# A change to a kernel

A Trainium2 kernel in raw Bass. Each change is traced through the code before it is run; then its result is given, and at the end why.

## The inputs

From the reference program:

~~~python
D_MODEL = 1024
BATCH = 1
SEQ = 2048
DEPTH = 1
DEC_BATCH = 8
DEC_SEQ = 4
PAST_LEN = 2048
PAGE_SIZE = 128
W_GROUP = D_MODEL // 4
D_MIX = 4 * W_GROUP
N_HEADS = 4
HEAD_DIM = W_GROUP // N_HEADS
N_IN_COLS = 9 * W_GROUP
CONV_A = 4
CONV_B = 3
RGLRU_C = 8.0
POOL_WINDOWS = (2, 4, 8, 16)
POOL_BUF = max(POOL_WINDOWS) - 1
POOL_GROUP = W_GROUP // len(POOL_WINDOWS)
D_FF = 4 * D_MODEL
Q_BLOCK = 128
SB_BIAS_INIT = -7.0
ALPHA = (2.0 * DEPTH) ** 0.25
BETA = (8.0 * DEPTH) ** -0.25
LN_EPS = 1e-5
kernel_name = "hybrid_parallel_heads_decode_step"
~~~

The reference program's inputs, by name, type and shape:

~~~text
x_prompt: float32 [1, 2048, 1024]
x_sample: float32 [8, 4, 1024]
cache_k: float32 [1, 160, 128, 4, 64]
cache_v: float32 [1, 160, 128, 4, 64]
state_rglru_h: float32 [1, 8, 256]
state_conv_a: float32 [1, 8, 3, 256]
state_conv_b: float32 [1, 8, 2, 256]
state_pool: float32 [1, 8, 15, 256]
page_table: int32 [8, 16]
ln_in_g: float32 [1024]
ln_in_b: float32 [1024]
w_in: float32 [1, 1024, 2304]
conv_a_w: float32 [1, 4, 256]
conv_a_b: float32 [1, 256]
lru_wa: float32 [1, 4, 64, 64]
lru_ba: float32 [1, 256]
lru_wx: float32 [1, 4, 64, 64]
lru_bx: float32 [1, 256]
lru_lambda: float32 [1, 256]
conv_b_w: float32 [1, 3, 256]
sb_bias: float32 [1, 4]
pool_w: float32 [1, 4, 64, 64]
pool_scale: float32 [1, 256]
w_out: float32 [1, 1024, 1024]
ln1_g: float32 [1, 1024]
ln1_b: float32 [1, 1024]
w_ff1: float32 [1, 1024, 4096]
w_ff2: float32 [1, 4096, 1024]
ln2_g: float32 [1, 1024]
ln2_b: float32 [1, 1024]
~~~

## The kernel

This version passes the check below. Parts that the changes do not touch are left out, as marked.

~~~python
from contextlib import ExitStack, contextmanager
import numpy as np
import concourse.bass as bass
from concourse import mybir
F32 = mybir.dt.float32
F32R = mybir.dt.float32r
I32 = mybir.dt.int32
ACT = mybir.ActivationFunctionType
ALU = mybir.AluOpType
P = 128
D = 1024
KT = D // P
SEQ = 2048
DECB, DECT = 8, 4
SMP = DECB * DECT
TOK = SEQ + SMP
BLK = 416
NB = TOK // BLK
ROW = 104
# ... lines 20 to 26 stand in the diff
NPG = 16
PAST = NPG * PAGE
QT = SEQ // P
CHW = 512
ALPHA = 2.0 ** 0.25
EPS = 1e-5
# ... lines 33 to 36 left out
ORDER = [(g, c) for g in (XA, GA, XB, GC, GB, XP, K, V, Q) for c in (0, 1)]
AT = {gc: n for n, gc in enumerate(ORDER)}
K0 = AT[K, 0]
PCW, PCB, PBA, PBX, PLAM, PBW, PSC, PINV, NPV = 0, 4, 5, 6, 7, 8, 11, 12, 13
# ... lines 41 to 52 stand in the diff
    return sum(-(-(m % QT + 1) // 4) for m in range(n))
def build(nc, x_all, w_all, pvec, lnp, rows2, gates_a, gates_x, poolw, sbh, sbr, masks, ident_d, ck, cv, ptab,
          st_h, st_a, st_b, st_p, y_out, kv_out, so_out):
    ctx = ExitStack()
    with ctx:
        def sb(name, shape, dt=F32, stack=ctx):
            return stack.enter_context(nc.sbuf_tensor(name, shape, dt))
        def sem(name):
            return ctx.enter_context(nc.semaphore(name))
        proj_d = nc.dram_tensor("proj_scratch", (NC_IN, P, TOK), F32, kind="Internal").ap()
        x1_d = nc.dram_tensor("x1_scratch", (KT, P, TOK), F32, kind="Internal").ap()
        y_d = nc.dram_tensor("mixed_scratch", (KT, P, TOK), F32, kind="Internal").ap()
        vn_d = nc.dram_tensor("vnew_scratch", (SMP, 2 * P), F32, kind="Internal").ap()
        PS = ctx.enter_context(nc.psum_tensor("PS", [P, 8, 512], F32))
        ident = sb("ident", [P, P])
        raw = sb("w_raw", [P, 2, KT * P])
        wh = sb("w_hi", [P, 2, KT * P], F32R)
        wl = sb("w_lo", [P, 2, KT * P], F32R)
        pv = sb("pv", [P, 2, NPV])
        ln_gb = sb("ln_gb", [P, 4, KT])
# ... lines 73 to 76 left out
        bn = sb("bn", [P, 4, 2, 6])
        mv = sb("mv", [P, 4, 2])
        var = sb("var", [P, 4])
        std = sb("std", [P, 4])
        rstd = sb("rstd", [P, 4])
        nmr = sb("nmr", [P, 4])
# ... lines 83 to 85 left out
        with ExitStack() as e1:
            xh = sb("x_hi", [P, KT, TOK], F32R, e1)
            xl = sb("x_lo", [P, KT, TOK], F32R, e1)
            with ExitStack() as e:
                xin = sb("xin", [P, NR, D], F32, e)
                nat1 = sb("nat1", [P, NR, D], F32, e)
# ... lines 92 to 111 left out
        with ExitStack() as e:
# ... lines 113 to 115 left out
            vN = sb("vN", [P, QT, P], F32, e)
            sP = sb("sP", [P, 2, SEQ], F32, e)
            nP = sb("nP", [P, 2, SEQ], F32, e)
            pP = sb("pP", [P, SEQ + 1], F32, e)
# ... lines 120 to 136 stand in the diff
        s_xin, s_t1st = sem("xin_in"), sem("x1_stored")
        s_ve, s_std, s_nmr = sem("var_made"), sem("std_made"), sem("nmr_made")
        s_nat = sem("tile_normalised")
        s_bt = sem("back_transposed")
        s_xh, s_xf, s_xl = sem("x_hi_made"), sem("x_full_made"), sem("x_lo_made")
# ... lines 142 to 166 left out
        s_yin, s_x1in = sem("y_in"), sem("x1_in")
        s_yh, s_yl = sem("y_hi_made"), sem("y_lo_made")
        s_step, s_oev, s_ft = sem("step_done"), sem("outproj_evacuated"), sem("forward_transposed")
        s_r, s_hh, s_hf, s_hl = sem("relu_made"), sem("h_hi_made"), sem("h_full_made"), sem("h_lo_made")
        s_fev = sem("mlp_evacuated")
        s_row, s_out, s_so = sem("row_scaled"), sem("y_stored"), sem("state_stored")
        s_rowfree = sem("nat3_free")
        def wait_apart(eng, sem, value):
            eng.wait_ge(sem, value)
            eng.nop(nofuse=True)
# ... lines 177 to 179 left out
            def up(self, ins):
                ins.then_inc(self.sem, 1)
                self.n += 1
            def sync(self):
                wait_apart(self.eng, self.sem, self.base + self.n)
            def op(self, ins):
                self.up(ins)
                self.sync()
            @contextmanager
            def loop(self, count, per):
                base, n = self.base, self.n
                with self.eng.Fori(0, count) as i:
                    self.base, self.n = base + n + i * per, 0
                    yield i
                    assert self.n == per, (self.n, per)
                self.base, self.n = base, n + count * per
        block = ctx.enter_context(nc.Block())
        @block.sync
        def _(sp):
# ... lines 199 to 202 left out
            def load_raw(slot, tile):
                sp.dma_start(raw[:, slot, :], w_all[bass.ds(tile, 1)].rearrange("o p n -> p (o n)")).then_inc(
                    s_raw[slot], 16)
# ... lines 206 to 281 left out
            with sp.Fori(0, DECB) as b:
                sp.wait_ge(s_vnuse, b + 1)
                sp.dma_start(vnew[:, :], vn_d[bass.ds(b * DECT, DECT)]).then_inc(s_vnin, 16)
                for c in range(4):
# ... lines 286 to 288 left out
                    for g in range(4):
                        sp.dma_start(vpg[:, c % 2, g, :], cv[bass.ds(ids[g], 1)].rearrange("o p n -> p (o n)")).then_inc(
                            s_vin[c % 2], 16)
            sp.wait_ge(s_yse, 4)
            for c in range(2):
                sp.dma_start(y_d[4 + c, :, SEQ:TOK], ycs[:, c, :]).then_inc(s_yst, 16)
# ... lines 295 to 298 left out
            with sp.Fori(0, 2) as hp:
                sp.wait_ge(s_pair, hp + 1)
                sp.dma_start(qT[:, :], proj_d[bass.ds(hp + AT[Q, 0], 1), :, 0:SEQ].rearrange("o p t -> p (o t)")).then_inc(s_qkv, 16)
                sp.dma_start(kT[:, :], kv_out[bass.ds(hp, 1), :, 0:SEQ].rearrange("o p t -> p (o t)")).then_inc(s_qkv, 16)
                sp.dma_start(vT[:, :], kv_out[bass.ds(hp + 2, 1), :, 0:SEQ].rearrange("o p t -> p (o t)")).then_inc(s_qkv, 16)
                sp.wait_ge(s_yc, hp * 32 + 32)
                sp.dma_start(y_d[bass.ds(hp + 4, 1), :, 0:SEQ].rearrange("o p t -> p (o t)"), ycT[:, :]).then_inc(s_ycs, 16)
# ... lines 306 to 325 stand in the diff
                        ins = pe.transpose(PS[:, 4 + k % 4, j * ROW:(j + 1) * ROW], nat[0:ROW, j, k * P:(k + 1) * P],
                                           ident[0:ROW, 0:ROW])
                    ins.then_inc(s_bt, 1)
            def step(slot, out, moving, first, last):
                for k in range(KT):
                    mh, ml = moving(k)
                    w_h, w_l = wh[:, slot, k * P:(k + 1) * P], wl[:, slot, k * P:(k + 1) * P]
                    pe.matmul(out, w_h, mh, start=(first and k == 0), stop=False)
                    pe.matmul(out, w_h, ml, start=False, stop=False)
                    ins = pe.matmul(out, w_l, mh, start=False, stop=(last and k == KT - 1))
                return ins
# ... lines 337 to 343 stand in the diff
                for u in range(2):
                    pe.wait_ge(s_wh, i * 2 + (u + 1))
                    pe.wait_ge(s_wl, i * 2 + (u + 1))
                    for b in range(NB):
                        pe.wait_ge(s_ev1, i * 10 + (5 * u + b + 1))
                        cols = slice(b * BLK, (b + 1) * BLK)
                        step(u, PS[:, b, 0:BLK], lambda k: (xh[:, k, cols], xl[:, k, cols]), True, True).then_inc(s_grp, 1)
            pe.wait_ge(s_const, CONST_ALL)
            pe.wait_ge(s_ev1, NB * NC_IN + NB)
            n = 0
            for c in range(2):
                for what in range(3):
                    pe.wait_ge(s_xc, 2 * c + (1 if what < 2 else 2))
                    src = mx[2] if what < 2 else mx[5]
                    for a in range(0, TOK, CHW):
# ... lines 359 to 361 left out
                        pe.matmul(PS[:, n % 4, 0:w], gsel[:, c, what, :], src[:, a:a + w], start=True, stop=True).then_inc(s_gps, 1)
# ... lines 363 to 367 left out
            for c in range(2):
                pe.transpose(PS[0:SMP, 6 + c, 0:P], kqs[:, 4 + c, :], ident[:, :]).then_inc(s_vnt, 1)
# ... lines 370 to 373 left out
            for b in range(DECB):
                for h in range(2):
                    ins = pe.matmul(PS[:, 5, 0:DECT], qsel(b, h), kqs[:, 2 + h, b * DECT:(b + 1) * DECT],
                                    start=(b == 0 and h == 0), stop=(b == DECB - 1 and h == 1))
            ins.then_inc(s_zn, 1)
            with pe.Fori(0, NPG // 4) as c:
                for b in range(DECB + 1):
                    if b < DECB:
                        pe.wait_ge(s_kin[b % 2], c * (64 * DECB // 2) + 64 * (b // 2 + 1))
                        pe.wait_ge(s_kte, c * DECB + (b + 1))
                        for h in range(2):
                            for g in range(4):
                                ins = pe.transpose(PS[:, 2 * (b % 2) + h, g * P:(g + 1) * P],
# ... lines 387 to 423 left out
            with pe.Fori(0, 2) as hp:
                pe.wait_ge(s_qkv, hp * 48 + 48)
                for g in range(4):
                    for j in range(4):
                        t = 4 * g + j
                        ins = pe.transpose(PS[:, 4 + g, j * P:(j + 1) * P], vT[:, t * P:(t + 1) * P], ident[:, :])
# ... lines 430 to 445 left out
                for n in range(2 * QT):
# ... lines 447 to 452 left out
                    groups = [list(range(a, min(a + 4, qt + 1))) for a in range(0, qt + 1, 4)]
                    def values(g, at):
                        pe.wait_ge(s_wt, hp * 80 + (at + 1))
                        for j, t in enumerate(groups[g]):
                            ins = pe.matmul(PS[HD * hl_:HD * hl_ + HD, 6 + n % 2, 0:P], vN[:, t, HD * hl_:HD * hl_ + HD],
                                            wtP[:, at % 2, j * P:(j + 1) * P], start=(t == 0), stop=(t == qt))
                        ins.then_inc(s_av, 1)
                    for g, ts in enumerate(groups):
                        if tg >= 2:
                            pe.wait_ge(s_wt, hp * 80 + (tg - 1))
                        for j, t in enumerate(ts):
                            ins = pe.transpose(PS[:, 4 + tg % 2, j * P:(j + 1) * P], sP[:, n % 2, t * P:(t + 1) * P], ident[:, :])
                        ins.then_inc(s_tr, 1)
                        if g:
                            values(g - 1, tg - 1)
                        tg += 1
# ... lines 469 to 518 stand in the diff
            def split_hi(slot, uses):
                act.wait_ge(s_raw[slot], uses * 16)
# ... lines 521 to 528 stand in the diff
            split_hi(0, 1)
            split_hi(1, 1)
            with act.Fori(0, NB) as b:
                act.wait_ge(s_ve, b + 1)
                act.activation(std[0:ROW, :], var[0:ROW, :], ACT.Sqrt).then_inc(s_std, 1)
                act.wait_ge(s_nmr, b + 1)
                for j in range(NR):
                    norm(xin[0:ROW, j, :], nat1[0:ROW, j, :], j, j)
                back_hi(b, 0, t1, lambda k: xh[:, k, bass.ds(b * BLK, BLK)])
                act.wait_ge(s_xf, b * KT + KT)
                act.dma_start(x1_d[:, :, bass.ds(b * BLK, BLK)].rearrange("k p t -> p k t"), t1[:, :, :]).then_inc(s_t1st, 16)
            act.sem_inc(s_ev1, 5)
            act.sem_inc(s_stg[0], 16)
            act.sem_inc(s_stg[1], 16)
            act.wait_ge(s_t1st, 16 * NB + 16)
            with act.Fori(0, NC_IN // 2) as i:
                for u in range(2):
                    act.wait_ge(s_stg[u], i * 16 + 16)
                    for b in range(NB):
                        act.wait_ge(s_grp, i * 10 + (5 * u + b + 1))
                        act.activation(stage[:, u, b * BLK:(b + 1) * BLK], PS[:, b, 0:BLK], ACT.Copy).then_inc(s_ev1, 1)
# ... lines 550 to 601 left out
            with act.Fori(0, 2) as hp:
# ... lines 603 to 606 left out
                def sig(n):
# ... lines 608 to 612 left out
                    for a in range(0, W, CHW):
# ... lines 614 to 617 left out
                        act.activation(nP[:, n % 2, a:a + w], PS[:, cc % 4, 0:w], ACT.Sigmoid, scale=-HD ** -0.5,
                                       bias=nbias_h[:, bass.ds(hp * 2 + hl_, 1)]).then_inc(s_sn, 1)
                        cc += 1
                sig(0)
                for n in range(2 * QT):
# ... lines 623 to 625 left out
                    for a in range(0, qt + 1, 4):
# ... lines 627 to 630 left out
                        act.activation(wtP[:, tg % 2, 0:w], PS[:, 4 + tg % 2, 0:w], ACT.Copy).then_inc(s_wt, 1)
                        tg += 1
            act.wait_ge(s_pair, 3)
            act.wait_ge(s_ycs, 48)
            act.wait_ge(s_yst, 32)
            for m in s_mst:
# ... lines 637 to 682 stand in the diff
            def split_lo(slot, n_hi):
                dve.wait_ge(s_wh, n_hi)
                dve.tensor_tensor(wl[:, slot, :], raw[:, slot, :], wh[:, slot, :].bitcast(F32), ALU.subtract).then_inc(s_wl, 1)
            def moments(srcs, width, seq):
                for j, src in enumerate(srcs):
                    for h in range(2):
                        ins = dve.bn_stats(bn[0:ROW, j, h, :], src[:, h * 512:(h + 1) * 512])
                own.up(ins)
                own.sync()
                for j in range(width):
                    ins = dve.bn_aggr(mv[0:ROW, j, :], bn[0:ROW, j, :, :])
                own.up(ins)
                own.sync()
                dve.tensor_scalar(var[0:ROW, 0:width], mv[0:ROW, 0:width, 1], EPS, None, ALU.add).then_inc(s_ve, 1)
                dve.wait_ge(s_std, seq + 1)
                own.up(dve.reciprocal(rstd[0:ROW, 0:width], std[0:ROW, 0:width]))
# ... lines 699 to 712 stand in the diff
            dve.memset(gsel[:, :, :, :], 0.0).then_inc(s_mzero, 1)
            dve.sem_inc(s_t1st, 16)
            dve.wait_ge(s_const, 32)
            split_lo(0, 1)
            split_lo(1, 2)
            with own.loop(NB, 3) as b:
                dve.wait_ge(s_xin, b * 16 + 16)
                moments([xin[0:ROW, j, :] for j in range(NR)], NR, b)
                dve.wait_ge(s_t1st, b * 16 + 16)
                cols = bass.ds(b * BLK, BLK)
                back_lo(b, 0, lambda k: t1[:, k, :], lambda k: xh[:, k, cols], lambda k: xl[:, k, cols], 0)
            with dve.Fori(0, NC_IN // 2) as i:
                for u in range(2):
                    dve.wait_ge(s_grp, i * 10 + (5 * u + 5))
                    split_lo(u, i * 2 + (u + 3))
            def op(ins):
                own.up(ins)
                own.sync()
# ... lines 731 to 838 left out
            for h in range(NH):
                rows = slice(HD * (h % 2), HD * (h % 2) + HD)
                a = (h // 2) * P + h * DECT
                dst = qbd[rows, a:a + DECB * 272].rearrange("p (b s) -> p b s", s=272)[:, :, 0:DECT]
# ... lines 843 to 853 left out
            for h in range(NH):
                rows = slice(HD * (h % 2), HD * (h % 2) + HD)
                src = PS[rows, 6 + h // 2, 0:DECB * 8].rearrange("p (b s) -> p b s", s=8)[:, :, DECT * (h % 2):DECT * (h % 2) + DECT]
# ... lines 857 to 861 left out
            dve.sem_inc(s_ycs, 16)
            dve.sem_inc(s_w, 1)
            with dve.Fori(0, 2) as hp:
# ... lines 865 to 871 left out
                for n in range(2 * QT):
# ... lines 873 to 875 left out
                    dve.tensor_tensor_scan(rev(pP[:, SEQ - W:SEQ]), rev(nP[:, n % 2, 0:W]), rev(nP[:, n % 2, 0:W]), 1.0,
                                           ALU.mult, ALU.bypass).then_inc(s_scan, 1)
                    dve.wait_ge(s_scan, hp * 32 + (n + 1))
                    dve.tensor_tensor(sP[:, n % 2, 0:W], sP[:, n % 2, 0:W], pP[:, SEQ - W + 1:SEQ + 1], ALU.mult).then_inc(s_w, 1)
                    if n >= 1:
                        result(n - 1)
                result(2 * QT - 1)
# ... lines 883 to 930 stand in the diff
            with pool.Fori(0, 2) as hp:
                for n in range(2 * QT):
                    W = (n % QT + 1) * P
                    wait_apart(pool, s_sn, hp * 80 + groups_until(n + 1))
                    for t, fill in ((sP, 0.0), (nP, 1.0)):
                        diag = t[:, n % 2, W - P:W]
                        ins = pool.affine_select(out=diag, in_=diag, compare_op=ALU.is_gt, fill=fill, base=0,
# ... lines 938 to 954 stand in the diff
def _channels(a):
    a = np.moveaxis(a, -1, 0)
    return np.ascontiguousarray(a.reshape((2, P) + a.shape[1:]))
def kernel(**inputs):
    import concourse.bacc as bacc
# ... lines 960 to 966 stand in the diff
    pvec = np.concatenate(per_channel, 1).reshape(2, P, NPV).transpose(1, 0, 2)
    lnp = np.stack([f[k].reshape(KT, P) for k in ("ln_in_g", "ln_in_b", "ln1_g", "ln1_b")]).transpose(2, 0, 1)
    rows2 = np.broadcast_to(np.stack([f["ln2_g"][0], f["ln2_b"][0]]), (P, 2, D))
    masks = np.zeros((P, DECT + 32), np.float32)
    masks[:, :DECT] = np.arange(DECT)[None] < (np.arange(P) % DECT)[:, None]
    for c in range(2):
        w = np.repeat(WINDOWS[2 * c:2 * c + 2], HD)[:, None]
        masks[:, DECT + 16 * c:DECT + 16 * c + 16] = 1.0 / np.minimum(w, np.arange(16)[None] + 1)
    n_pool = f["cache_k"].shape[1]
    arrays = {
        "x_all": np.concatenate([f["x_prompt"].reshape(SEQ, D), f["x_sample"].reshape(SMP, D)]),
        "w_all": w_all, "pvec": pvec, "lnp": lnp, "rows2": rows2,
        "gates_a": f["lru_wa"][0], "gates_x": f["lru_wx"][0], "poolw": f["pool_w"][0],
        "sbh": np.broadcast_to(f["sb_bias"][0], (P, NH)),
        "sbr": np.tile(np.repeat(f["sb_bias"][0], DECT), DECB)[:, None],
# ... lines 982 to 1010 left out
~~~

## The check

Each version is built for the chip and then run in the instruction-level simulator with its race detector on. The run must end, and the outputs must be finite and agree with the reference within bounds. A version can fail by a data race, a semaphore race, a deadlock, NaN or inf, wrong values, a read of memory that it has not written, or a refusal by the build. The simulator fills memory that was never written with NaN and refuses most reads of bytes that still belong to an earlier tile.

## Change 1, to the kernel above

~~~diff
--- before.py
+++ after.py
@@ -20,7 +20,19 @@
 NR = BLK // ROW
 NC_IN = 18
 FT = 32
-STEPS = KT + FT + KT * (FT // KT)
+HF = FT // 2
+NN = 8
+D1 = 4
+PRO = KT + NN
+SA_, SB_ = 0, HF - NN
+SC_ = SB_ + HF
+SD_ = SC_ + HF
+SE_ = SD_ + D1
+SD2 = SE_ + KT
+SN_ = SD2 + HF - D1
+STEPS = SN_ + NN
+LAST = STEPS - KT - NN
+TOTAL = PRO + (NB - 1) * STEPS + LAST
 HD = 64
 NH = 4
 PAGE = 128
@@ -41,12 +53,15 @@
 SO_H, SO_A, SO_B, SO_P = 0, 1 + DECB, 1 + DECB + BUFA * (1 + DECB), 1 + DECB + (BUFA + BUFB) * (1 + DECB)
 SO_N = (1 + DECB) * (1 + BUFA + BUFB + BUFP)
 NAT0 = NR
+NATB = NAT0 + NR * NB
 CONST_ALL = 16 * 18
 def ext_of(tile, halo):
     a = SEQ + halo
     return tile[:, a:a + DECB * (halo + DECT)].rearrange("p (b t) -> p b t", b=DECB)
 def new_of(tile):
     return tile[:, SEQ:TOK].rearrange("p (b t) -> p b t", b=DECB)
+def tile_of(t, k):
+    return t[:, bass.ds(k, 1), :].rearrange("p o t -> p (o t)")
 def rev(ap):
     return ap[:, ::-1]
 def groups_until(n):
@@ -120,17 +135,17 @@
             wtP = sb("wtP", [P, 2, CHW], F32, e)
             ycT = sb("ycT", [P, SEQ], F32, e)
         with ExitStack() as e:
-            hh = sb("h_hi", [P, FT, BLK], F32R, e)
-            hl = sb("h_lo", [P, FT, BLK], F32R, e)
+            hh = sb("h_hi", [P, HF, BLK], F32R, e)
+            hl = sb("h_lo", [P, HF, BLK], F32R, e)
             ah = sb("a_hi", [P, KT, BLK], F32R, e)
             al = sb("a_lo", [P, KT, BLK], F32R, e)
-            t3 = sb("t3", [P, KT, BLK], F32, e)
-            nat3 = sb("nat3", [P, NR * D], F32, e)
+            xr = sb("x_residual", [P, KT, BLK], F32, e)
+            acc = sb("mlp_sum", [P, KT, BLK], F32, e)
+            nat3 = sb("nat3", [P, NR, D], F32, e)
+            yin = sb("y_block", [P, KT, BLK], F32, e)
             rbuf = sb("rbuf", [P, 2, BLK], F32, e)
             hf = sb("hf", [P, BLK], F32, e)
             gb2 = sb("gb2", [P, 2, D], F32, e)
-        nat3t = nat3[:, :].rearrange("p (j d) -> p j d", j=NR)
-        yin = nat3[:, 0:KT * BLK].rearrange("p (k t) -> p k t", k=KT)
         s_const = sem("const_in")
         s_raw = [sem("raw_in0"), sem("raw_in1")]
         s_wh, s_wl = sem("w_hi_made"), sem("w_lo_made")
@@ -306,20 +321,26 @@
             sp.wait_ge(s_pair, 3)
             sp.wait_ge(s_ycs, 48)
             const(gb2[:, :, :], rows2)
-            with sp.Fori(0, NB) as b:
-                with sp.Fori(0, (STEPS - 2) // 2) as i:
+            def load_step(n, tile, u):
+                sp.wait_ge(s_wl, n + (NC_IN - 1))
+                load_raw(u, tile)
+            W0 = NC_IN + PRO
+            with sp.Fori(1, PRO // 2) as i:
+                for u in range(2):
+                    load_step(i * 2 + u, i * 2 + (NC_IN + u), u)
+            with sp.Fori(0, NB - 1) as b:
+                with sp.Fori(0, STEPS // 2) as i:
                     for u in range(2):
-                        sp.wait_ge(s_wl, b * STEPS + i * 2 + (NC_IN + u + 1))
-                        load_raw(u, i * 2 + (NC_IN + 2 + u))
-                for u in range(2):
-                    sp.wait_ge(s_wl, b * STEPS + (NC_IN + STEPS - 2 + u + 1))
-                    load_raw(u, NC_IN + u)
+                        load_step(b * STEPS + i * 2 + (PRO + u), i * 2 + (W0 + u), u)
+            for first, count, skip in ((0, SE_, 0), (SE_, LAST - SE_, KT)):
+                with sp.Fori(0, count // 2) as i:
+                    for u in range(2):
+                        load_step(i * 2 + (PRO + (NB - 1) * STEPS + first + u), i * 2 + (W0 + first + skip + u), u)
             sp.wait_ge(s_out, 16 * NR * NB)
         @block.tensor
         def _(pe):
-            def back(b, base):
-                nat = nat1 if base == 0 else nat3t
-                for k in range(KT):
+            def back(b, base, nat, ks=range(KT)):
+                for k in ks:
                     if k >= 4:
                         pe.wait_ge(s_xf, b * KT + (base + k - 3))
                     for j in range(NR):
@@ -337,7 +358,7 @@
             pe.wait_ge(s_const, 32)
             with pe.Fori(0, NB) as b:
                 pe.wait_ge(s_nat, b * NR + (NAT0 + NR))
-                back(b, 0)
+                back(b, 0, nat1)
             pe.wait_ge(s_xh, NB * KT)
             pe.wait_ge(s_xl, NB * KT)
             with pe.Fori(0, NC_IN // 2) as i:
@@ -469,50 +490,114 @@
                     values(len(groups) - 1, tg - 1)
                 pe.wait_ge(s_yc, hp * 32 + 32)
                 pe.sem_inc(s_pair, 1)
-            with pe.Fori(0, NB) as b:
-                pe.wait_ge(s_yh, b * 2 + 2)
-                pe.wait_ge(s_yl, b * 2 + 2)
+            def weights(n):
+                pe.wait_ge(s_wh, n + (NC_IN + 1))
+                pe.wait_ge(s_wl, n + (NC_IN + 1))
+            a_parts = lambda k: (ah[:, k, :], al[:, k, :])
+            def out_proj(n, blk, before_first):
+                pe.wait_ge(s_yh, blk * 2 + 2)
+                pe.wait_ge(s_yl, blk * 2 + 2)
                 for s in range(KT):
-                    pe.wait_ge(s_wh, b * STEPS + (NC_IN + s + 1))
-                    pe.wait_ge(s_wl, b * STEPS + (NC_IN + s + 1))
-                    if s >= 4:
-                        pe.wait_ge(s_oev, b * KT + (s - 3))
-                    step(s % 2, PS[:, s % 4, 0:BLK], lambda k: (ah[:, k, :], al[:, k, :]), True, True).then_inc(s_step, 1)
-                def forward(pair, done):
-                    pe.wait_ge(s_nat, done)
-                    for jj in range(2):
-                        j = 2 * pair + jj
-                        for k in range(KT):
-                            ins = pe.transpose(PS[0:ROW, 4 + 2 * jj + k // 4, (k % 4) * P:(k % 4 + 1) * P],
-                                               t3[:, k, j * ROW:(j + 1) * ROW], ident[:, :])
-                    ins.then_inc(s_ft, 1)
-                pe.wait_ge(s_oev, b * KT + KT)
-                for pair in range(2):
-                    forward(pair, b * 8 + (NAT0 + NR * NB + 2 * pair))
-                pe.wait_ge(s_nat, b * 8 + (NAT0 + NR * NB + 4))
-                back(b, NB * KT)
-                pe.wait_ge(s_xh, b * KT + (NB * KT + KT))
-                wait_apart(pe, s_xl, b * KT + (NB * KT + KT))
-                with pe.Fori(0, FT // 4) as i:
+                    weights(n + s)
+                    if s < 4:
+                        before_first(s)
+                    else:
+                        pe.wait_ge(s_oev, blk * KT + (s - 3))
+                    step(s % 2, PS[:, s % 4, 0:BLK], a_parts, True, True).then_inc(s_step, 1)
+            def ffn1(n, f, u):
+                weights(n)
+                pe.wait_ge(s_r, f + 1)
+                step(u % 2, PS[:, u % 4, 0:BLK], a_parts, True, True).then_inc(s_step, 1)
+            def ffn2(n, o, h, u, free, before=lambda q: None):
+                for q in range(2):
+                    before(q)
+                    weights(n + q)
+                    pe.wait_ge(s_hh, h + KT * (q + 1))
+                    pe.wait_ge(s_hl, h + (KT * (q + 1) + 1))
+                    if q == 0:
+                        pe.wait_ge(s_fev, o + 1)
+                        free()
+                    step(q, PS[:, u % 4, 0:BLK], lambda k: (hh[:, KT * q + k, :], hl[:, KT * q + k, :]),
+                         q == 0, q == 1).then_inc(s_step, 1)
+            def forward(src, lnb, j):
+                pe.wait_ge(s_nat, lnb + (NATB + j - 1))
+                for k in range(KT):
+                    bank = 4 + 2 * (j % 2) + k // 4
+                    ins = pe.transpose(PS[0:ROW, bank, (k % 4) * P:(k % 4 + 1) * P], src[:, k, j * ROW:(j + 1) * ROW], ident[:, :])
+                ins.then_inc(s_ft, 1)
+            def back1(blk, lnb, q):
+                if q == 0:
+                    pe.wait_ge(s_nat, lnb + (NATB + NR))
+                back(blk, NB * KT, nat3, range(2 * q, 2 * q + 2))
+            def split_x1(blk):
+                pe.wait_ge(s_xh, blk * KT + (NB * KT + KT))
+                wait_apart(pe, s_xl, blk * KT + (NB * KT + KT))
+            def ffn_body(b, n):
+                with pe.Fori(0, (HF - NN) // 4) as i:
                     for u in range(4):
-                        pe.wait_ge(s_wh, b * STEPS + i * 4 + (NC_IN + KT + u + 1))
-                        pe.wait_ge(s_wl, b * STEPS + i * 4 + (NC_IN + KT + u + 1))
-                        pe.wait_ge(s_r, b * FT + i * 4 + (u + 1))
-                        step(u % 2, PS[:, u, 0:BLK], lambda k: (ah[:, k, :], al[:, k, :]), True, True).then_inc(s_step, 1)
-                pe.wait_ge(s_hh, b * FT + FT)
-                wait_apart(pe, s_hl, b * FT + (FT + 1))
-                with pe.Fori(0, KT // 2) as i:
-                    for u in range(2):
-                        pe.wait_ge(s_fev, b * KT + i * 2 + (u + 1))
-                        for q in range(4):
-                            s = 4 * u + q
-                            pe.wait_ge(s_wh, b * STEPS + i * 8 + (NC_IN + KT + FT + s + 1))
-                            pe.wait_ge(s_wl, b * STEPS + i * 8 + (NC_IN + KT + FT + s + 1))
-                            step(s % 2, PS[:, u, 0:BLK], lambda k: (hh[:, 8 * q + k, :], hl[:, 8 * q + k, :]),
-                                 q == 0, q == 3).then_inc(s_step, 1)
-                pe.wait_ge(s_fev, b * KT + (KT + 2))
-                for pair in range(2):
-                    forward(pair, b * 8 + (NAT0 + NR * NB + 4 + 2 * pair))
+                        ffn1(n + i * 4 + u, b * FT + i * 4 + (NN + u), u)
+                with pe.Fori(0, 2) as i:
+                    for u in range(4):
+                        ffn2(n + i * 8 + (SB_ + 2 * u), b * (2 * KT) + i * 4 + u, b * FT, u,
+                             lambda: pe.wait_ge(s_r, b * FT + (HF + u + 1)))
+                with pe.Fori(0, HF // 4) as i:
+                    for u in range(4):
+                        pe.wait_ge(s_fev, b * (2 * KT) + (KT + u + 1))
+                        ffn1(n + i * 4 + (SC_ + u), b * FT + i * 4 + (HF + u), u)
+            def iteration_tail(b, n):
+                ln1, ln2 = b * 8 + 4, b * 8 + 8
+                def output(o, free, before=lambda q: None):
+                    at = SD_ if o < D1 // 2 else SD2 - D1
+                    ffn2(n + (at + 2 * o), b * (2 * KT) + (KT + o), b * FT + HF, o, free, before)
+                for o in range(D1 // 2):
+                    output(o, lambda: pe.wait_ge(s_r, b * FT + (FT + o + 1)))
+                def bank_free(s):
+                    if s < D1 // 2:
+                        pe.wait_ge(s_fev, b * (2 * KT) + (KT + s + 5))
+                    else:
+                        pe.wait_ge(s_r, b * FT + (FT + s + 1))
+                out_proj(n + SE_, b + 1, bank_free)
+                def norm1(d):
+                    if d == 1:
+                        pe.wait_ge(s_oev, b * KT + 2 * KT)
+                    if 1 <= d <= NR:
+                        forward(xr, ln1, d - 1)
+                    if 6 <= d < 10:
+                        back1(b + 1, ln1, d - 6)
+                for o in range(D1 // 2, KT):
+                    output(o, lambda: pe.wait_ge(s_oev, b * KT + (KT + min(o + 5, KT))),
+                           lambda q: norm1(2 * o - D1 + q))
+                split_x1(b + 1)
+                for a in range(NN):
+                    if a == 1:
+                        pe.wait_ge(s_fev, b * (2 * KT) + (2 * KT + 4))
+                    if 1 <= a <= NR:
+                        forward(acc, ln2, a - 1)
+                    if a < 4:
+                        pe.wait_ge(s_fev, b * (2 * KT) + (KT + a + 9))
+                    ffn1(n + (SN_ + a), b * FT + (FT + a), a)
+            out_proj(0, 0, lambda s: None)
+            pe.wait_ge(s_oev, KT)
+            for j in range(NR):
+                forward(xr, 0, j)
+            for q in range(4):
+                back1(0, 0, q)
+            split_x1(0)
+            for a in range(NN):
+                ffn1(KT + a, a, a)
+            with pe.Fori(0, NB - 1) as b:
+                n = b * STEPS + PRO
+                ffn_body(b, n)
+                iteration_tail(b, n)
+            b, n = NB - 1, (NB - 1) * STEPS + PRO
+            ffn_body(b, n)
+            with pe.Fori(0, 2) as i:
+                for u in range(4):
+                    ffn2(n + (SD_ + 2 * u) + i * 8, b * (2 * KT) + KT + u + i * 4, b * FT + HF, u,
+                         lambda: pe.wait_ge(s_r, b * FT + (FT + u + 1)))
+            pe.wait_ge(s_fev, NB * 2 * KT + 4)
+            for j in range(NR):
+                forward(acc, 8 * b + 4, j)
         @block.scalar
         def _(act):
             own = Tally(act, s_act)
@@ -521,8 +606,8 @@
                 act.activation(wh[:, slot, :], raw[:, slot, :], ACT.Copy).then_inc(s_wh, 1)
             def norm(src, dst, j, col):
                 act.activation(dst, src, ACT.Identity, bias=nmr[0:ROW, col:col + 1], scale=rstd[0:ROW, col:col + 1]).then_inc(s_nat, 1)
-            def back_hi(b, base, full, hi):
-                for k in range(KT):
+            def back_hi(b, base, full, hi, ks=range(KT)):
+                for k in ks:
                     wait_apart(act, s_xf, b * KT + (base + k + 1))
                     act.activation(hi(k), full[:, k, :], ACT.Copy).then_inc(s_xh, 1)
             act.wait_ge(s_const, 32)
@@ -637,46 +722,100 @@
                 act.wait_ge(m, 32)
             act.sem_inc(s_r, 4)
             act.sem_inc(s_rowfree, 1)
-            act.sem_inc(s_ft, 1)
-            with act.Fori(0, NB) as b:
-                def hi_after(s, off):
-                    act.wait_ge(s_step, b * STEPS + s + (off + 1))
-                    slot = off % 2
-                    act.wait_ge(s_raw[slot], b * (STEPS * 8) + s * 8 + (NC_IN * 8 + 16 + (off - slot) * 8 + 16))
-                    act.activation(wh[:, slot, :], raw[:, slot, :], ACT.Copy).then_inc(s_wh, 1)
-                act.wait_ge(s_rowfree, b + 1)
-                act.wait_ge(s_ft, b * 4 + 1)
-                cols = bass.ds(b * BLK, BLK)
-                act.dma_start(yin, y_d[:, :, cols].rearrange("k p t -> p k t")).then_inc(s_yin, 16)
-                act.dma_start(t3[:, :, :], x1_d[:, :, cols].rearrange("k p t -> p k t")).then_inc(s_x1in, 16)
-                act.wait_ge(s_yin, b * 16 + 16)
+            def hi_after(n, u):
+                act.wait_ge(s_step, n + 1)
+                act.wait_ge(s_raw[u], n * 8 + (NC_IN + 4 - u) * 8)
+                act.activation(wh[:, u, :], raw[:, u, :], ACT.Copy).then_inc(s_wh, 1)
+            def cols(blk):
+                return bass.ds(blk * BLK, BLK)
+            def load_y(blk):
+                act.dma_start(yin[:, :, :], y_d[:, :, cols(blk)].rearrange("k p t -> p k t")).then_inc(s_yin, 16)
+            def load_x1(blk):
+                act.dma_start(xr[:, :, :], x1_d[:, :, cols(blk)].rearrange("k p t -> p k t")).then_inc(s_x1in, 16)
+            def split_y(blk):
+                act.wait_ge(s_yin, blk * 16 + 16)
                 for g in range(2):
                     act.activation(ah[:, 4 * g:4 * g + 4, :], yin[:, 4 * g:4 * g + 4, :], ACT.Copy).then_inc(s_yh, 1)
-                for s in range(KT):
-                    hi_after(0, s)
-                def ln_scale(seq, dsts):
-                    for pair in range(2):
-                        act.wait_ge(s_ve, b * 4 + (NB + seq + pair + 1))
-                        act.activation(std[0:ROW, 0:2], var[0:ROW, 0:2], ACT.Sqrt).then_inc(s_std, 1)
-                        act.wait_ge(s_nmr, b * 4 + (NB + seq + pair + 1))
-                        for jj in range(2):
-                            j = 2 * pair + jj
-                            norm(PS[0:ROW, 4 + 2 * jj:6 + 2 * jj, :].rearrange("p a b -> p (a b)"), nat3t[0:ROW, j, :], j, jj)
+            def ln_std(lnb, j):
+                act.wait_ge(s_ve, lnb + (NB + j + 1))
+                act.activation(std[0:ROW, j:j + 1], var[0:ROW, j:j + 1], ACT.Sqrt).then_inc(s_std, 1)
+            def ln_norm(lnb, j):
+                act.wait_ge(s_nmr, lnb + (NB + j + 1))
+                bank = 4 + 2 * (j % 2)
+                norm(PS[0:ROW, bank:bank + 2, :].rearrange("p a b -> p (a b)"), nat3[0:ROW, j, :], j, j)
+            def hidden_hi(f, at, u):
+                act.wait_ge(s_hf, f + 1)
+                act.activation(rbuf[:, u % 2, :], PS[:, u % 4, 0:BLK], ACT.Relu).then_inc(s_r, 1)
+                wait_apart(act, s_r, f + 5)
+                act.activation(tile_of(hh, at), rbuf[:, u % 2, :], ACT.Square).then_inc(s_hh, 1)
+            def back_hi1(blk, q):
+                back_hi(blk, NB * KT, xr, lambda k: ah[:, k, :], range(2 * q, 2 * q + 2))
+            def norm1_task(blk, lnb, d):
+                if 0 < d <= NR:
+                    ln_norm(lnb, d - 1)
+                if d < NR:
+                    ln_std(lnb, d)
+                if 5 <= d < 9:
+                    back_hi1(blk, d - 5)
+            load_y(0)
+            load_x1(0)
+            split_y(0)
+            for s in range(KT):
+                hi_after(s, s % 2)
+            for d in range(9):
+                norm1_task(0, 0, d)
+            for a in range(NN):
+                hi_after(KT + a, a % 2)
+                hidden_hi(a, a, a)
+            def ffn_body(b, n):
+                with act.Fori(0, (HF - NN) // 4) as i:
+                    for u in range(4):
+                        hi_after(n + i * 4 + u, u % 2)
+                        hidden_hi(b * FT + i * 4 + (NN + u), i * 4 + (NN + u), u)
+                with act.Fori(0, HF // 4) as i:
+                    for u in range(4):
+                        hi_after(n + i * 4 + (SB_ + u), u % 2)
+                yield
+                with act.Fori(0, HF // 4) as i:
+                    for u in range(4):
+                        hi_after(n + i * 4 + (SC_ + u), u % 2)
+                        hidden_hi(b * FT + i * 4 + (HF + u), i * 4 + u, u)
+            with act.Fori(0, NB - 1) as b:
+                n = b * STEPS + PRO
                 act.wait_ge(s_yl, b * 2 + 2)
-                ln_scale(0, None)
-                back_hi(b, NB * KT, t3, lambda k: ah[:, k, :])
-                with act.Fori(0, FT // 4) as i:
-                    for u in range(4):
-                        hi_after(i * 4, KT + u)
-                        act.wait_ge(s_hf, b * FT + i * 4 + (u + 1))
-                        act.activation(rbuf[:, u % 2, :], PS[:, u, 0:BLK], ACT.Relu).then_inc(s_r, 1)
-                        wait_apart(act, s_r, b * FT + i * 4 + (u + 5))
-                        act.activation(hh[:, bass.ds(i * 4 + u, 1), :].rearrange("p o t -> p (o t)"), rbuf[:, u % 2, :],
-                                       ACT.Square).then_inc(s_hh, 1)
-                with act.Fori(0, KT // 2) as i:
-                    for s in range(8):
-                        hi_after(i * 8, KT + FT + s)
-                ln_scale(2, None)
+                load_y(b + 1)
+                part = ffn_body(b, n)
+                next(part)
+                act.wait_ge(s_fev, b * (2 * KT) + (KT + 4))
+                load_x1(b + 1)
+                next(part, None)
+                split_y(b + 1)
+                for s in range(SD_, SD2):
+                    hi_after(n + s, s % 2)
+                for d in range(SN_ - SD2):
+                    hi_after(n + (SD2 + d), d % 2)
+                    if d == 1:
+                        act.wait_ge(s_rowfree, b + 1)
+                    norm1_task(b + 1, b * 8 + 4, d)
+                for a in range(NN):
+                    hi_after(n + (SN_ + a), a % 2)
+                    hidden_hi(b * FT + (FT + a), a, a)
+                    if 0 < a <= NR:
+                        ln_norm(b * 8 + 8, a - 1)
+                    if a < NR:
+                        ln_std(b * 8 + 8, a)
+            b, n = NB - 1, (NB - 1) * STEPS + PRO
+            for _ in ffn_body(b, n):
+                pass
+            with act.Fori(0, (HF - 2) // 2) as i:
+                for u in range(2):
+                    hi_after(n + i * 2 + (SD_ + u), u)
+            act.wait_ge(s_rowfree, NB)
+            for j in range(NR + 1):
+                if j:
+                    ln_norm(b * 8 + 4, j - 1)
+                if j < NR:
+                    ln_std(b * 8 + 4, j)
         @block.vector
         def _(dve):
             own = Tally(dve, s_dve)
@@ -699,14 +838,16 @@
                 own.sync()
                 dve.scalar_tensor_tensor(out=nmr[0:ROW, 0:width], in0=mv[0:ROW, 0:width, 0], scalar=-1.0,
                                          in1=rstd[0:ROW, 0:width], op0=ALU.mult, op1=ALU.mult).then_inc(s_nmr, 1)
-            def back_lo(b, base, full, hi, lo, which):
-                for n in range(KT + 1):
-                    if n < KT:
-                        dve.wait_ge(s_bt, b * KT + (base + n + 1))
-                        dve.tensor_scalar(full(n), PS[:, 4 + n % 4, 0:BLK], ln_gb[:, which, n:n + 1], ln_gb[:, which + 1, n:n + 1],
+            def back_lo(b, base, full, hi, lo, which, ks=range(KT)):
+                ks = list(ks)
+                for n in range(len(ks) + 1):
+                    if n < len(ks):
+                        k = ks[n]
+                        dve.wait_ge(s_bt, b * KT + (base + k + 1))
+                        dve.tensor_scalar(full(k), PS[:, 4 + k % 4, 0:BLK], ln_gb[:, which, k:k + 1], ln_gb[:, which + 1, k:k + 1],
                                           ALU.mult, ALU.add).then_inc(s_xf, 1)
                     if n:
-                        k = n - 1
+                        k = ks[n - 1]
                         dve.wait_ge(s_xf, b * KT + (base + k + 1))
                         dve.wait_ge(s_xh, b * KT + (base + k + 1))
                         dve.tensor_tensor(lo(k), full(k), hi(k).bitcast(F32), ALU.subtract).then_inc(s_xl, 1)
@@ -883,48 +1024,115 @@
             dve.wait_ge(s_pair, 3)
             dve.wait_ge(s_ycs, 48)
             dve.sem_inc(s_hf, 2)
-            dve.sem_inc(s_fev, 2)
+            dve.sem_inc(s_fev, 4)
             dve.sem_inc(s_hl, 1)
-            with own.loop(NB, 12) as b:
-                def lo_after(s, off):
-                    dve.wait_ge(s_step, b * STEPS + s + (off + 1))
-                    split_lo(off % 2, b * STEPS + s + (NC_IN + off + 3))
-                dve.wait_ge(s_yin, b * 16 + 16)
+            def lo_after(n, u):
+                dve.wait_ge(s_step, n + 1)
+                split_lo(u, n + (NC_IN + 3))
+            def split_y(blk):
+                dve.wait_ge(s_yin, blk * 16 + 16)
                 for g in range(2):
-                    dve.wait_ge(s_yh, b * 2 + (g + 1))
+                    dve.wait_ge(s_yh, blk * 2 + (g + 1))
                     dve.tensor_tensor(al[:, 4 * g:4 * g + 4, :], yin[:, 4 * g:4 * g + 4, :], ah[:, 4 * g:4 * g + 4, :].bitcast(F32),
                                       ALU.subtract).then_inc(s_yl, 1)
-                dve.wait_ge(s_x1in, b * 16 + 16)
+            def out_proj(n, blk):
+                dve.wait_ge(s_x1in, blk * 16 + 16)
                 for s in range(KT):
-                    lo_after(0, s)
-                    dve.scalar_tensor_tensor(out=t3[:, s, :], in0=t3[:, s, :], scalar=ALPHA, in1=PS[:, s % 4, 0:BLK],
+                    lo_after(n + s, s % 2)
+                    dve.scalar_tensor_tensor(out=xr[:, s, :], in0=xr[:, s, :], scalar=ALPHA, in1=PS[:, s % 4, 0:BLK],
                                              op0=ALU.mult, op1=ALU.add).then_inc(s_oev, 1)
-                def ln_moments(seq):
-                    for pair in range(2):
-                        dve.wait_ge(s_ft, b * 4 + (seq + pair + 2))
-                        moments([PS[0:ROW, 4 + 2 * jj:6 + 2 * jj, :].rearrange("p a b -> p (a b)") for jj in range(2)], 2,
-                                b * 4 + (NB + seq + pair))
-                ln_moments(0)
-                back_lo(b, NB * KT, lambda k: t3[:, k, :], lambda k: ah[:, k, :], lambda k: al[:, k, :], 2)
-                with dve.Fori(0, FT // 4) as i:
+            def hidden_lo(f, at, u):
+                dve.wait_ge(s_r, f + 5)
+                dve.wait_ge(s_hl, f + 1)
+                dve.tensor_tensor(hf[:, :], rbuf[:, u % 2, :], rbuf[:, u % 2, :], ALU.mult).then_inc(s_hf, 1)
+                dve.wait_ge(s_hf, f + 3)
+                dve.wait_ge(s_hh, f + 1)
+                dve.tensor_tensor(tile_of(hl, at), hf[:, :], tile_of(hh, at).bitcast(F32), ALU.subtract).then_inc(s_hl, 1)
+            def ln_var(lnb, j):
+                dve.wait_ge(s_ft, lnb + (j + 1))
+                bank = 4 + 2 * (j % 2)
+                for h in range(2):
+                    ins = dve.bn_stats(bn[0:ROW, j, h, :], PS[0:ROW, bank + h, :])
+                own.up(ins)
+                own.sync()
+                own.up(dve.bn_aggr(mv[0:ROW, j, :], bn[0:ROW, j, :, :]))
+                own.sync()
+                dve.tensor_scalar(var[0:ROW, j:j + 1], mv[0:ROW, j, 1:2], EPS, None, ALU.add).then_inc(s_ve, 1)
+            def ln_nmr(lnb, j):
+                dve.wait_ge(s_std, lnb + (NB + j + 1))
+                own.up(dve.reciprocal(rstd[0:ROW, j:j + 1], std[0:ROW, j:j + 1]))
+                own.sync()
+                dve.scalar_tensor_tensor(out=nmr[0:ROW, j:j + 1], in0=mv[0:ROW, j, 0:1], scalar=-1.0,
+                                         in1=rstd[0:ROW, j:j + 1], op0=ALU.mult, op1=ALU.mult).then_inc(s_nmr, 1)
+            def norm_task(lnb, d):
+                if 0 < d <= NR:
+                    ln_nmr(lnb, d - 1)
+                if d < NR:
+                    ln_var(lnb, d)
+            def back_task(blk, d):
+                if 5 <= d < 9:
+                    back_lo(blk, NB * KT, lambda k: xr[:, k, :], lambda k: ah[:, k, :], lambda k: al[:, k, :], 2,
+                            range(2 * d - 10, 2 * d - 8))
+            def output(o, u, half):
+                dst, ps = tile_of(acc, o), PS[:, u % 4, 0:BLK]
+                if half == 0:
+                    dve.scalar_tensor_tensor(out=dst, in0=tile_of(xr, o), scalar=ALPHA, in1=ps, op0=ALU.mult,
+                                             op1=ALU.add).then_inc(s_fev, 1)
+                else:
+                    dve.tensor_tensor(dst, dst, ps, ALU.add).then_inc(s_fev, 1)
+            def ffn_body(b, n):
+                with dve.Fori(0, (HF - NN) // 4) as i:
                     for u in range(4):
-                        lo_after(i * 4, KT + u)
-                        dve.wait_ge(s_r, b * FT + i * 4 + (u + 5))
-                        dve.wait_ge(s_hl, b * FT + i * 4 + (u + 1))
-                        dve.tensor_tensor(hf[:, :], rbuf[:, u % 2, :], rbuf[:, u % 2, :], ALU.mult).then_inc(s_hf, 1)
-                        dve.wait_ge(s_hf, b * FT + i * 4 + (u + 3))
-                        dve.wait_ge(s_hh, b * FT + i * 4 + (u + 1))
-                        f = bass.ds(i * 4 + u, 1)
-                        dve.tensor_tensor(hl[:, f, :].rearrange("p o t -> p (o t)"), hf[:, :],
-                                          hh[:, f, :].rearrange("p o t -> p (o t)").bitcast(F32), ALU.subtract).then_inc(s_hl, 1)
-                with dve.Fori(0, KT // 2) as i:
-                    for u in range(2):
-                        for q in range(4):
-                            lo_after(i * 8, KT + FT + 4 * u + q)
-                        tk = t3[:, bass.ds(i * 2 + u, 1), :].rearrange("p o t -> p (o t)")
-                        dve.scalar_tensor_tensor(out=tk, in0=tk, scalar=ALPHA, in1=PS[:, u, 0:BLK],
-                                                 op0=ALU.mult, op1=ALU.add).then_inc(s_fev, 1)
-                ln_moments(2)
+                        lo_after(n + i * 4 + u, u % 2)
+                        hidden_lo(b * FT + i * 4 + (NN + u), i * 4 + (NN + u), u)
+                with dve.Fori(0, 2) as i:
+                    for u in range(4):
+                        for q in range(2):
+                            lo_after(n + i * 8 + (SB_ + 2 * u + q), q)
+                        output(i * 4 + u, u, 0)
+                with dve.Fori(0, HF // 4) as i:
+                    for u in range(4):
+                        lo_after(n + i * 4 + (SC_ + u), u % 2)
+                        hidden_lo(b * FT + i * 4 + (HF + u), i * 4 + u, u)
+                dve.wait_ge(s_fev, b * (2 * KT) + (KT + 4))
+            split_y(0)
+            out_proj(0, 0)
+            for d in range(9):
+                norm_task(0, d)
+                back_task(0, d)
+            for a in range(NN):
+                lo_after(KT + a, a % 2)
+                hidden_lo(a, a, a)
+            with own.loop(NB - 1, 24) as b:
+                n = b * STEPS + PRO
+                ffn_body(b, n)
+                split_y(b + 1)
+                for s in range(D1):
+                    lo_after(n + (SD_ + s), s % 2)
+                    if s % 2:
+                        output(s // 2, s // 2, 1)
+                out_proj(n + SE_, b + 1)
+                for d in range(SN_ - SD2):
+                    lo_after(n + (SD2 + d), d % 2)
+                    if d % 2:
+                        output((D1 + d) // 2, (D1 + d) // 2, 1)
+                    norm_task(b * 8 + 4, d)
+                    back_task(b + 1, d)
+                for a in range(NN):
+                    lo_after(n + (SN_ + a), a % 2)
+                    hidden_lo(b * FT + (FT + a), a, a)
+                    norm_task(b * 8 + 8, a)
+            b, n = NB - 1, (NB - 1) * STEPS + PRO
+            ffn_body(b, n)
+            for o in range(KT):
+                if o < KT - 1:
+                    for q in range(2):
+                        lo_after(n + (SD_ + 2 * o + q), q)
+                else:
+                    dve.wait_ge(s_step, TOTAL)
+                output(o, o, 1)
+            for d in range(NR + 1):
+                norm_task(b * 8 + 4, d)
         @block.gpsimd
         def _(pool):
             own = Tally(pool, s_pool)
@@ -938,17 +1146,19 @@
                                                  pattern=[[-1, P]], channel_multiplier=1)
                     ins.then_inc(s_msk, 1)
             pool.wait_ge(s_const, CONST_ALL + 16)
-            with own.loop(NB, NR) as b:
+            def store_rows(b, lnb):
                 for j in range(NR):
-                    pool.wait_ge(s_nat, b * 8 + (NAT0 + NR * NB + 4 + j + 1))
-                    row = nat3t[0:ROW, j, :]
-                    own.up(pool.tensor_tensor(row, row, gb2[0:ROW, 0, :], ALU.mult))
-                    own.sync()
+                    pool.wait_ge(s_nat, lnb + (NATB + j + 1))
+                    row = nat3[0:ROW, j, :]
+                    own.op(pool.tensor_tensor(row, row, gb2[0:ROW, 0, :], ALU.mult))
                     pool.tensor_tensor(row, row, gb2[0:ROW, 1, :], ALU.add).then_inc(s_row, 1)
                     pool.wait_ge(s_row, b * NR + (j + 1))
                     pool.dma_start(y_out[bass.ds(b * BLK + j * ROW, ROW)], row).then_inc(s_out, 16)
                 pool.wait_ge(s_out, b * (16 * NR) + 16 * NR)
                 pool.sem_inc(s_rowfree, 1)
+            with own.loop(NB - 1, NR) as b:
+                store_rows(b, b * 8 + 8)
+            store_rows(NB - 1, (NB - 1) * 8 + 4)
 def _tiles(w, rows, cols):
     a = w.reshape(rows, KT, P, cols, P)
     return a.transpose(3, 0, 2, 1, 4).reshape(cols * rows, P, KT * P)
@@ -960,7 +1170,11 @@
     from concourse.bass_utils import run_bass_kernel_spmd
     f = {k: np.asarray(v) for k, v in inputs.items()}
     w_in = _tiles(f["w_in"][0], 1, NC_IN)[[2 * g + c for g, c in ORDER]]
-    w_all = np.concatenate([w_in, _tiles(f["w_out"][0], 1, KT), _tiles(f["w_ff1"][0], 1, FT), _tiles(f["w_ff2"][0], 4, KT)])
+    w_o, w_1 = _tiles(f["w_out"][0], 1, KT), _tiles(f["w_ff1"][0], 1, FT)
+    w_2 = _tiles(f["w_ff2"][0], 4, KT).reshape(KT, 4, P, KT * P)
+    w_2 = [w_2[:, 2 * h:2 * h + 2].reshape(HF, P, KT * P) for h in range(2)]
+    iteration = [w_1[NN:HF], w_2[0], w_1[HF:], w_2[1][:D1], w_o, w_2[1][D1:], w_1[:NN]]
+    w_all = np.concatenate([w_in, w_o, w_1[:NN]] + iteration)
     per_channel = [f["conv_a_w"][0].T, f["conv_a_b"][0][:, None], f["lru_ba"][0][:, None], f["lru_bx"][0][:, None],
                    f["lru_lambda"][0][:, None], f["conv_b_w"][0].T, f["pool_scale"][0][:, None],
                    np.repeat(np.float32(1.0) / np.array(WINDOWS, np.float32), HD)[:, None]]
~~~

### Trace

**Step 1. Hunks in order.**
- Constants: HF=16, NN=8, D1=4, PRO=16, SB_=8, SC_=24, SD_=40, SE_=44, SD2=52, SN_=64, STEPS=72, LAST=56, TOTAL=16+4·72+56=360. NATB=4+20=24. `tile_of` is new.
- Buffers: `hh`/`hl` halve to 16 tiles; `t3` becomes `xr` and `acc`; `yin` gets its own memory; `nat3` is 3-D.
- sync: weight stream re-indexed (`load_step`).
- tensor: out-projection and first norm of block b+1 interleaved with block b's second half, block b's last norm with the first eight `ffn1` steps of block b+1; banks 0-3 for sums, 4-7 for transposes.
- scalar, vector: matching order; norms go row by row; `s_ft` start increment removed; `s_fev` starts at 4.
- gpsimd: `store_rows`. Host: `w_all` reordered, 106 tiles.

**Step 2. Weight order and loads.** Tiles: 18 w_in, 8 w_o (18-25), 8 w_1 (26-33), then from W0=34 the iteration 8+16+16+4+8+12+8=72. These match offsets 0, 8, 24, 40, 44, 52, 64. `w_2[:, 2h:2h+2]` reshaped is output-major, q inner, as `ffn2` steps. Load n waits `s_wl >= n+17`: for n=2 that is 19, so step 0's low part exists and raw slot 0 is read out. The last block loads 44 tiles, then 12 from W0+52, ending at tile 97 of 106. The projection already leaves s_wl at 2+18=20, which covers steps 0 and 1.

**Step 3. hi_after / lo_after.** `s_raw[u] >= n*8+(22-u)*8`: n=0,u=0 gives 176 = 11 loads in slot 0 (nine w_in, step 0, step 2). n=1,u=1 gives 176 too. `split_lo(u, n+21)` asks for the wh of step n+2. Scalar's trips: 16 prologue, 8+16+16+12+12+8=72 per iteration, last 40+14=54: steps up to 55 prepared. Vector: last 40+7·2=54, and output 7 uses `s_step, TOTAL`=360. All section bases are even, so slots match parity.

**Step 4. Is a bank in 0-3 overwritten early?** `ffn1` waits `s_r >= f+1`; with 4 seeded this is relu f-4, same bank. `ffn2` first half, i=0,u=0,b=0: `s_r >= 17` is relu 12, bank 0; i=1: `s_fev >= 5` is output 0. Section SC_: `s_fev >= 9+u` is 5+u outputs, so output 4+u has left bank u. Tail outputs 0,1 wait relu 28,29. `bank_free`: s=0 needs s_fev ≥ 13, nine outputs, so second-half output 0; s=2 needs relu 30. Outputs from 2: o=2 waits seven evacuations, so s=6 (bank 2) is gone; o=3 waits eight. `s_fev >= o+1` covers outputs 4-7 against 0-3. In SN_, a=0: s_fev ≥ 17 is 13 outputs, including second-half output 4. Each access closes on a printed wait.

**Step 5. Banks 4-7.** `forward` j=0 waits s_nat ≥ lnb+23, three norms of the previous round, so rows 0 and 2 (banks 4,5) are read; j=1 needs all four; j=2 waits norm 0 of this round. `back1` q=0 waits lnb+28. The next forward follows `split_x1`, whose s_xl wait implies all s_xf evacuations. Scalar reads a bank pair only after `s_nmr`, which follows vector's bn_stats on it. No collision appears. An accumulation open in banks 0-3 is untouched by a transpose in 4-7: the Trainium skill limits the clear to the bank written.

**Step 6. Norm counters.** s_ft now starts at 0 and gains one per row; `lnb+j+1`=1 for the first. Rounds use lnb 0, then 8b+4 and 8b+8, last 36: 4+4·8=36. s_ve, s_std and s_nmr start at NB=5 from the first phase. Tally: three per row (bn_stats, bn_aggr, reciprocal), 24 for two rounds, as `own.loop(NB - 1, 24)` asserts. Gpsimd: store b waits 8b+8+24+j+1, b=0: 33, the first LN2 row; prologue 25-28 and LN1(1) 29-32 precede. Overwriting nmr/rstd column j needs forward j, which already waited on the old norm j.

**Step 7. ah/al reuse.** `split_y(b+1)` comes after scalar's `hi_after(n+39)`, so every `ffn1` of block b is finished; vector has lo_after(39). Steps 40-43 read hh/hl only. `back_hi1` writes ah at d=5, after step 57, while out-projection ended at 51. DVE's reading of ah in `split_y` is closed by PE's `s_yl` wait ahead of step 44.

**Step 8. xr, acc, yin, nat3, hh.** `load_x1(b+1)` waits s_fev ≥ 16b+12: all eight first-half outputs, the last readers of the residual; the earlier scalar and tensor reads precede them through s_xh, s_xl and s_step. acc is rewritten after vector saw s_ft of all four rows of the previous LN2. `load_y(b+1)` waits `s_yl >= 2b+2`. nat3: LN1(b+1) waits `s_rowfree >= b+1`, one seed plus b stores; LN2 norms depend on forward transposes issued behind `back1`. The last uses rowfree 5 = 1+4. hh slots 0-15 rewritten in SC_ after step 24 ends, hence after ffn2 steps 8-23; slots 0-7 in SN_ after step 64.

**Step 9. Can the interleave hang?** Tail, b=0: tensor at d=1 issues forward 0 once s_oev is 16, then step 53; vector d=0 waits for that forward after lo_after(52), and step 53 needs only hi/lo 51. Forward 2 at d=3 precedes step 55 and needs norm 0, which scalar does after hi_after(53); step 53 is then done. Forward 3 at d=4 needs norm 1, after step 54. back1 at d=6 needs norm 3, after step 56. q=2 at d=8 needs xf of k=1,2: k=2 is done by vector at d=6 (after step 58), fed by back1 q=1 at d=7; step 58 is behind tensor already. q=3 at d=9 needs k=3,4: k=4 is done at vector d=7 after step 59, its transpose issued at d=8. Inside a vector task the xh wait meets scalar's task of the same d. SN_ repeats the pattern: forward 2 at a=3 needs norm 0 after step 65. Scalar's s_fev wait before SC_ depends on hi 23, already issued. No cycle.

**Step 10. hidden counters and space.** PE's `s_hh >= h+8(q+1)`, s_hl one more for its seed; f runs 0-7 prologue, 8-15, 16-31, then FT+a. The rbuf guard `s_hf >= f+1` is f-2 finished. Space: 53,248+26,624+39,936+16,384+3,328+1,664+8,192=149,376 bytes, against 176,000 before. Operands are two-input SBUF or one PSUM input. The gb2 address moves; waits on earlier stores of whatever lay there are partly left out, though s_pair 3 and s_ycs 48 precede the load.

**Step 11. Weighing.** Weight indices, banks, buffers and counters all close. The riskiest new access is the reload of xr under the still-running block, closed by `act.wait_ge(s_fev, b * (2 * KT) + (KT + 4))`. What remains is the unseen gb2 overlap and expression handling in the builder. A pass is expected.

Verdict before the run: it passes the check (chance of passing: 84 in 100).

### Result

The version passed the check.

## Why change 1 passed

A near version failed with a data race:

~~~text
RaceCondition: Single-core race (core 0)
WRITE(nat3) without proper synchronization with prior op READ(nat3) that updates y_stored to 208, but this WRITE only waited on y_stored >= 192. The prior op is SDMA packets on SWDGE queue 0 (qPoolDynamic) engines 0,1,2,3,4,5,6,7,8,9,10,11,12,13,14 (#12 on engine 0).
Prior Instruction I-11798 :  PL DMACopy out=[dt.float32@y_out_set:R[Pool_tmp_11796][[1024, 104], [1, 1024]], R64[Pool_bcreg1_lo:Pool_bcreg1_hi]] in=[dt.float32@nat3_set:[[4096, 104], [1, 1024]], R64[Pool_bcreg1_lo:Pool_bcreg1_hi]] queue=qPoolDynamic mode=Copy oob_is_err=True cce_op=AluOpType.bypass single_packet=False ant_dge_precooked=False  update:S[y_stored]+=16
[cut]
~~~

From that version to this one:

~~~diff
--- before.py
+++ after.py
@@ -811,4 +811,5 @@
                 for u in range(2):
                     hi_after(n + i * 2 + (SD_ + u), u)
+            act.wait_ge(s_rowfree, NB)
             for j in range(NR + 1):
                 if j:
~~~

The easiest break is the reuse of `nat3` by the last block's final norm. All three norm uses write the same four rows, and gpsimd's `pool.dma_start(y_out[...], row)` reads them. Inside the loop scalar waits `act.wait_ge(s_rowfree, b + 1)`. At b=3 that is 4: one seed plus the stores of blocks 0 to 2, or 3·64 = 192 on `s_out`. Block 3's stores are issued after that wait, in response to its LN2 norms. The peeled last block then writes `nat3[0:ROW, j, :]` again through `ln_norm`. The printed line `act.wait_ge(s_rowfree, NB)` asks for 5, the seed plus four blocks, and gpsimd raises it only after `pool.wait_ge(s_out, b * (16 * NR) + 16 * NR)`, which is 256 at b=3.

The near version lacks that one line. Its message fits exactly: the read updates `y_stored` to 208, the first store of block 3, while the write had waited only for 192. The writing instruction is not printed; it is likely the last block's norm of row 0. Transposes and `s_nat` order the norms among themselves, not the store's read. The rule, that the write needs the store's completion, comes from the message. The Trainium skill's DMA page likewise says data movement is done only at the full semaphore count. Whether the overlap would occur on a chip was not run.

The trace in hindsight. Step 8 decided it: "The last uses rowfree 5 = 1+4" is the count the near version lacks. The closing step nevertheless ranked the `xr` reload as riskiest.

Step 9 is false in two places, without harm. "q=2 at d=8 needs xf of k=1,2": `s_xf` is awaited at `base + k - 3`, so k=4,5 need k=0,1. "q=3 at d=9 needs k=3,4": k=6,7 need k=2,3. Vector makes these at d=5 and d=6, earlier than assumed, so no cycle follows.

Step 10's doubt over `gb2` memory rested partly on left-out lines. The pass settles that doubt and expression handling for the simulator only.

To carry over. When a loop's last iteration is peeled, recount every buffer-free wait for the peeled copy: here the final norm needed the store count of the block before it, one above the loop's last wait.
